# A change to a kernel

A Trainium2 kernel in Tile. Each change is traced through the code before it is run; then its result is given, and at the end why.

## The inputs

From the reference program:

~~~python
D_MODEL = 2048
BATCH = 1
SEQ = 256
DEPTH = 1
DEC_BATCH = 8
DEC_SEQ = 4
PAST_LEN = 2048
PAGE_SIZE = 128
N_META = 16
D_FF = 256 * ((8 * D_MODEL // 3 + 255) // 256)
W_POOL = D_MODEL // 2
W_SSM = D_MODEL // 2
POOL_WINDOWS = (2, 4, 8, 16)
N_POOL_GROUPS = len(POOL_WINDOWS)
POOL_GW = W_POOL // N_POOL_GROUPS
POOL_HIST = max(POOL_WINDOWS) - 1
SSM_GS = 16
N_SSM_GROUPS = W_SSM // SSM_GS
SSM_STATE = 64
W_IN = W_POOL + W_SSM + 2 * D_MODEL
RMS_EPS = 1e-6
kernel_name = "gated_pool_s5_macaron_decoder_step"
~~~

The reference program's inputs, by name, type and shape:

~~~text
x_prompt: float32 [1, 256, 2048]
x_sample: float32 [8, 4, 2048]
state_pool: float32 [1, 8, 15, 1024]
state_ssm_re: float32 [1, 8, 64, 64]
state_ssm_im: float32 [1, 8, 64, 64]
meta_tokens: float32 [16, 2048]
norm_ffn1: float32 [1, 2048]
ffn1_w_gate: float32 [1, 2048, 5632]
ffn1_w_up: float32 [1, 2048, 5632]
ffn1_w_down: float32 [1, 5632, 2048]
norm_mix: float32 [1, 2048]
w_in: float32 [1, 2048, 6144]
b_gate: float32 [1, 4096]
pool_w: float32 [1, 4, 256, 256]
pool_scale: float32 [1, 1024]
ssm_lambda_re: float32 [1, 64, 64]
ssm_lambda_im: float32 [1, 64, 64]
ssm_log_dt: float32 [1, 64]
ssm_b_re: float32 [1, 64, 64, 16]
ssm_b_im: float32 [1, 64, 64, 16]
ssm_c_re: float32 [1, 64, 16, 64]
ssm_c_im: float32 [1, 64, 16, 64]
ssm_d: float32 [1, 1024]
glu_w: float32 [1, 1024, 1024]
glu_b: float32 [1, 1024]
w_branch_a: float32 [1, 1024, 2048]
w_branch_b: float32 [1, 1024, 2048]
w_out: float32 [1, 2048, 2048]
norm_ffn2: float32 [1, 2048]
ffn2_w_gate: float32 [1, 2048, 5632]
ffn2_w_up: float32 [1, 2048, 5632]
ffn2_w_down: float32 [1, 5632, 2048]
final_norm: float32 [2048]
~~~

## The kernel

This version passes the check below. Parts that the changes do not touch are left out, as marked.

~~~python
import math
from contextlib import ExitStack
import concourse.bass as bass
import concourse.tile as tile
from concourse import mybir
from concourse.masks import make_identity
from concourse._compat import with_exitstack
F32 = mybir.dt.float32
F32R = mybir.dt.float32r
I32 = mybir.dt.int32
AF = mybir.ActivationFunctionType
ALU = mybir.AluOpType
PSUM = bass.MemoryType.PSUM
DRAM = bass.MemoryType.DRAM
P = 128
D = 2048
KD = D // P
DFF = 5632
NF = DFF // P
NMETA = 16
NPR = 256
NB = 8
NS = 4
NT = NMETA + NPR + NB * NS
NL = NT - NMETA
S0 = NMETA + NPR
EPS = 1e-6
FC = 4
KC = 4
AHEAD = 1
RAW = 4
SETRATE = 1.25
MIXRATE = 2.2
WP = 1024
KW = WP // P
HIST = 15
WINDOWS = (2, 4, 8, 16)
NJ = 32
JB = 2
# ... lines 40 to 45 stand in the diff
RSQRT_BITS = 1597463007.0 - 2147483648.0
TOK = [(0, 128), (128, 128), (256, 48)]
VROWS = {"norm_ffn1": (0, 16), "norm_mix": (16, 16), "norm_ffn2": (32, 16), "final_norm": (48, 16),
         "b_gate": (64, 32), "pool_scale": (96, 8), "ssm_d": (104, 8), "glu_b": (112, 8)}
def host_consts():
    import numpy as np
    c = np.zeros((P, NT + NTV + 2), np.float32)
    c[:, :NT] = 1.0
    c[:, 0] = 0.0
    c[:, S0:NT:NS] = 0.0
    c[:, NT:NT + 16] = np.arange(16)
    c[:, NT + 16:NT + NTV] = 16 * np.arange(NA)
    par = (np.arange(P) // 16) % 2
    c[:, NT + NTV] = par == 0
    c[:, NT + NTV + 1] = par == 1
    s = np.zeros((32, NT), np.float32)
    for b in range(NB):
        s[b, S0 + b * NS] = s[NB + b, S0 + b * NS] = 1.0
# ... lines 64 to 66 left out
def nm(g, s):
    g.uid += 1
    return f"{s}_{g.uid}"
def weight_order():
    def cols(name, c0, kd):
        return [(name, k0, KC, c0) for k0 in range(0, kd, KC)]
    def ffn_order(i):
        out = []
        down = lambda c: [(f"ffn{i}_w_down", c * FC, FC, q * 256) for q in range(8)]
        for p in range(NF // 2):
            out += cols(f"ffn{i}_w_gate", p * 256, KD) + cols(f"ffn{i}_w_up", p * 256, KD)
# ... lines 78 to 81 left out
    for p in range(KW // 2):
        out += cols("w_in", WP + p * 256, KD)
    for p in range(KW // 2):
        out += cols("w_in", p * 256, KD)
    out += [("pool_w", 0, 4, 0), ("pool_w", 4, 4, 0)]
    for p in range(KD // 2):
        out += cols("w_in", 2 * WP + p * 256, KD) + cols("w_branch_a", p * 256, KW)
    for p in range(KD // 2):
        out += cols("w_in", 2 * WP + D + p * 256, KD)
    for p in range(KW // 2):
        out += cols("glu_w", p * 256, KW)
    for p in range(KD // 2):
        out += cols("w_branch_b", p * 256, KW)
# ... lines 95 to 97 left out
class Weights:
# ... lines 99 to 103 left out
    def load(self):
# ... lines 105 to 107 left out
        name, k0, kk, c0 = self.order[i]
        if name == "pool_w":
            src = g.I[name][0].rearrange("g (k p) c -> p (g k) c", p=P)[:, k0:k0 + kk]
        else:
            src = g.I[name][0][k0 * P:(k0 + kk) * P, c0:c0 + 256].rearrange("(k p) c -> p k c", p=P)
        self.raw[i] = self.pool.tile([P, KC, 256], F32, tag="raw", name=nm(g, "raw"), bufs=RAW)
        g.nc.sync.dma_start(self.raw[i], src)
        self.loaded += 1
    def high(self):
        i = self.nhi
        if i < len(self.order):
            hi = self.pool.tile([P, KC, 256], F32R, tag="whi", name=nm(self.g, "whi"), bufs=AHEAD + 2)
            self.g.nc.scalar.copy(hi, self.raw[i])
            self.parts[i] = hi
            self.nhi += 1
    def low(self):
        i = self.nlo
        if i < len(self.order):
            raw, hi = self.raw.pop(i), self.parts[i]
            lo = self.pool.tile([P, KC, 256], F32R, tag="wlo", name=nm(self.g, "wlo"), bufs=AHEAD + 2)
# ... lines 128 to 130 left out
    def take(self, *key):
# ... lines 132 to 134 left out
        return self.parts.pop(i)
def setup(ctx, tc, I):
    g = Ctx()
    nc = tc.nc
    g.tc, g.nc, g.I = tc, nc, I
    g.uid = 0
    g.side, g.rate, g.owed, g.post, g.paused = None, 0, 0.0, [], False
    g.dram = ctx.enter_context(tc.tile_pool(name="dram", bufs=1, space=DRAM))
    g.const = ctx.enter_context(tc.tile_pool(name="const", bufs=1))
    g.w = Weights(g, ctx.enter_context(tc.tile_pool(name="wpool", bufs=2)))
    g.act = ctx.enter_context(tc.tile_pool(name="act", bufs=1))
    g.parts = {"X": (g.act, 2 * KD)}
    g.psum = ctx.enter_context(tc.tile_pool(name="psum", bufs=5, space=PSUM))
    g.psaux = ctx.enter_context(tc.tile_pool(name="psaux", bufs=3, space=PSUM))
    g.ident = g.const.tile([P, P], F32, name="ident")
    make_identity(nc, g.ident)
    g.ones = g.const.tile([P, P], F32, name="ones")
    nc.vector.memset(g.ones, 1.0)
    g.vec = g.const.tile([P, 120], F32, name="vec")
    g.hc = g.const.tile([P, NT + NTV + 2], F32, name="hc")
    g.isc = g.dram.tile([32, JB, NT], F32R, name="isc")
    return g
def load_vectors(g, pool):
    nc, I = g.nc, g.I
# ... lines 159 to 169 stand in the diff
def step(g):
    g.w.high()
    flush(g)
    g.w.low()
    g.w.load()
    g.owed += g.rate
    while g.owed >= 1.0:
        g.owed -= 1.0
        got = next(g.side, None) if g.side is not None else None
        if got is None:
            g.side = None
        if got == PAUSE:
            g.rate, g.owed, g.paused = 0, 0.0, True
def flush(g):
    post, g.post = g.post, []
    for f in post:
        f()
def drain(g):
    while g.side is not None:
        if next(g.side, None) is None:
            g.side = None
def mm3(g, ps, wh, wl, x, start, stop):
    mm = g.nc.tensor.matmul
    mm(ps, wh, x[0], start=start, stop=False)
    mm(ps, wh, x[1], start=False, stop=False)
    mm(ps, wl, x[0], start=False, stop=stop)
def bank(g, name, aux=False):
    return (g.psaux if aux else g.psum).tile([P, 512], F32, tag="ps", name=nm(g, name))
def part(g, which, n):
    pool, bufs = g.parts[which]
    return pool.tile([P, NT], F32R, tag=which, name=nm(g, which), bufs=bufs)[:, :n]
def split(g, src, n, which, scale=None):
    nc = g.nc
    hi, lo = part(g, which, n), part(g, which, n)
    if scale is None:
        nc.scalar.copy(hi, src)
        nc.vector.tensor_tensor(lo, src, hi.bitcast(F32), ALU.subtract)
    else:
        nc.scalar.activation(hi, src, AF.Copy, scale=scale)
        nc.vector.scalar_tensor_tensor(lo, src, scale, hi.bitcast(F32), ALU.mult, ALU.subtract)
    return hi, lo
def splits(g, srcs, n, which):
    nc = g.nc
    out = [(part(g, which, n), part(g, which, n)) for _ in srcs]
    for (hi, lo), src in zip(out, srcs):
        nc.scalar.copy(hi, src)
    for (hi, lo), src in zip(out, srcs):
        nc.vector.tensor_tensor(lo, src, hi.bitcast(F32), ALU.subtract)
    return out
class Norm:
    def __init__(self, g, gain, n, which):
        self.g, self.gain, self.n, self.which = g, gain, n, which
# ... lines 222 to 237 stand in the diff
    def square(self, xt):
        g, n, nc = self.g, self.n, self.g.nc
        if self.acc is None:
            self.acc = g.act.tile([P, NT], F32, tag="acc", name=nm(g, "acc"))[:, :n]
            nc.scalar.activation(self.acc, xt, AF.Square)
        else:
# ... lines 244 to 278 stand in the diff
                xn = pool.tile([P, NT], F32, tag="gs", name=nm(g, "xn"), bufs=2)[:, :n]
                nc.vector.scalar_tensor_tensor(xn, xt, vcol(g, self.gain, m), pr, ALU.mult, ALU.mult)
            if held is not None:
                nc.vector.tensor_tensor(held[1], held[2], held[0].bitcast(F32), ALU.subtract)
            if xt is not None:
# ... lines 284 to 300 stand in the diff
    nc, I = g.nc, g.I
# ... lines 302 to 325 stand in the diff
    for k0 in range(0, kd, KC):
        if before is not None:
            before(k0 // KC)
        wh, wl = g.w.take(name, k0, KC, c0)
        for kk in range(KC):
            k = k0 + kk
            for f in range(2):
                fs = slice(f * P, (f + 1) * P)
                mm3(g, ps[f], wh[:, kk, fs], wl[:, kk, fs], xs[k], k == 0, k == kd - 1)
        step(g)
    return ps
def ffn(g, pool, norm, i, hpart, done, before=None):
    nc, n = g.nc, norm.n
    h = []
    nchunk = NF // FC
# ... lines 341 to 346 stand in the diff
            for ps in pg:
                t = pool.tile([P, NT], F32, tag="gs", name=nm(g, "gs"), bufs=2)[:, :n]
                nc.vector.tensor_tensor(t, ps, norm.r, ALU.mult)
                nc.scalar.activation(t, t, AF.Silu)
                gs.append(t)
        g.post.append(gated)
        pu = proj(g, f"ffn{i}_w_up", p * 256, norm.x, n, KD)
        def upped():
            us = [pool.tile([P, NT], F32, tag="us", name=nm(g, "us"), bufs=2)[:, :n] for _ in range(2)]
            for f in range(2):
                nc.vector.tensor_tensor(us[f], pu[f], norm.r, ALU.mult)
            for f in range(2):
# ... lines 359 to 364 stand in the diff
    def down(c):
        for q in range(8):
            wh, wl = g.w.take(f"ffn{i}_w_down", c * FC, FC, q * 256)
            pss = []
            for dd in range(2):
                ds_ = slice(dd * P, (dd + 1) * P)
                ps = bank(g, "dn")[:, :n]
                for kk in range(FC):
                    mm3(g, ps, wh[:, kk, ds_], wl[:, kk, ds_], h[c * FC + kk], kk == 0, kk == FC - 1)
                pss.append(ps)
            def out(m=q * 2, pss=pss):
                for dd in range(2):
                    added(m + dd, pss[dd])
                if c == nchunk - 1:
                    done(m)
            step(g)
            g.post.append(out)
# ... lines 382 to 386 left out
def dexp(g, pool, dst, src):
    nc = g.nc
    shape = [P, NJ]
    a, n, q, rd = (pool.tile(shape, F32, tag=f"ex{i}", name=nm(g, "ex")) for i in range(4))
    ni = pool.tile(shape, I32, tag="exi", name=nm(g, "exi"))
    nc.vector.tensor_scalar(a, src, -100.0, 89.0, ALU.max, ALU.min)
# ... lines 393 to 402 left out
    nc.vector.tensor_tensor(dst, q, ni.bitcast(F32), ALU.mult)
def ssm_setup(g):
    nc, I, tc = g.nc, g.I, g.tc
    V = nc.vector
    tt, ts_, stt = V.tensor_tensor, V.tensor_scalar, V.scalar_tensor_tensor
    C = g.const
    g.rdec = C.tile([P, NJ], F32, name="rdec")
    g.clhs = [C.tile([P, NJ, 32], F32, name=f"clhs{i}") for i in range(3)]
    g.esc = [g.dram.tile([P, 3, JB, NT], F32, name=f"esc{b}") for b in range(NJ // JB)]
    g.bsc = [g.dram.tile([P, 3 * JB, P], F32R, name=f"bsc{b}") for b in range(NJ // JB)]
    tv = g.hc[:, NT:NT + NTV]
    with ExitStack() as cs_:
        sp = cs_.enter_context(tc.tile_pool(name="ssmset", bufs=1))
        T = lambda name, shape, **k: sp.tile(shape, F32, name=nm(g, name), tag=name, **k)
        pr = T("pr", [96, P])
# ... lines 418 to 421 left out
        for _ in range(3):
            yield 1
        V.tensor_copy(pr[64:96].rearrange("j (a p) -> j a p", a=2), ld[64:96].unsqueeze(2).to_broadcast([32, 2, 64]))
        ps = bank(g, "pt", aux=True)
# ... lines 426 to 429 left out
        dt, th, f, fh = T("dt", [P, NJ]), T("th", [P, NJ]), T("f", [P, NJ]), T("fh", [P, NJ])
# ... lines 431 to 444 left out
        lbr, lbi, cr, ci, dn, t0 = (T(f"l{i}", [P, NJ]) for i in range(6))
        nr = T("nr", [P, NJ])
        yield 1
        c1 = ExitStack()
        sp = c1.enter_context(tc.tile_pool(name="ssmtab", bufs=1))
        T = lambda name, shape, **k: sp.tile(shape, F32, name=nm(g, name), tag=name, **k)
# ... lines 451 to 501 left out
        for b in range(NJ // JB):
            ee = T("ee", [P, 3, JB, NT], bufs=2)
            e0 = T("e0", [P, JB, NT])
            t2 = T("e1", [P, JB, NT])
# ... lines 506 to 542 left out
        sp = cs_.enter_context(tc.tile_pool(name="ssmmat", bufs=1))
        T = lambda name, shape, **k: sp.tile(shape, F32, name=nm(g, name), tag=name, **k)
        h0 = [T(f"h0{i}", [P, NB, NJ]) for i in range(2)]
        for i, name in enumerate(("state_ssm_re", "state_ssm_im")):
            src = I[name][0].rearrange("b (j a) p -> (b j) (a p)", a=2)
# ... lines 548 to 570 left out
        SB = [P, NJ, 16]
        bb = [T(f"bb{i}", SB) for i in range(2)]
        for i, name in enumerate(("ssm_b_re", "ssm_b_im")):
            nc.gpsimd.dma_start(bb[i], I[name][0].rearrange("(j a) p c -> (a p) j c", a=2))
        bc = lambda t: t.unsqueeze(2).to_broadcast(SB)
        m1, m2 = T("q0", SB), T("q1", SB)
        bx = [T(f"q{i + 2}", SB) for i in range(3)]
# ... lines 578 to 587 left out
        cs = [T(f"cs{i}", [P, 8, 64]) for i in range(3)]
        for i, name in enumerate(("ssm_c_im", "ssm_c_re")):
            nc.gpsimd.dma_start(cs[2 - i], I[name][0].rearrange("(i g) c p -> (g c) i p", i=8))
        tt(cs[0], cs[1], cs[2], ALU.subtract)
        yield 1
        cx = [T(f"cx{i}", [P, 8, 2, 64]) for i in range(3)]
        for i in range(3):
            for a in range(2):
                ts_(cx[i][:, :, a], cs[i], g.hc[:, NT + NTV + a:NT + NTV + a + 1], None, ALU.mult)
                yield 1
        G = 4
        bds = {}
        def spread(h, i):
            if i == 0:
                bds[h] = T("bd", [P, G, 3, P], bufs=2)
                nc.gpsimd.memset(bds[h], 0.0)
            hj = slice(h * G, (h + 1) * G)
            bv = bds[h][:, :, i, :96].rearrange("p j (r a c) -> p j r a c", r=3, a=2)
            for a in range(2):
                for r in range(3):
                    nc.scalar.copy(bv[a * 64:(a + 1) * 64, :, r, a], bx[i][a * 64:(a + 1) * 64, hj])
            for r in range(2):
                nc.scalar.copy(bds[h][:, :, i, 96 + r * NB:96 + (r + 1) * NB], ah[i][:, :, hj].rearrange("p b j -> p j b"))
        def turned(h, q, jj, bl):
            ps = bank(g, "bt", aux=True)
            for i in range(3):
                nc.tensor.transpose(ps[:, i * P:(i + 1) * P], bds[h][:, q * JB + jj, i], g.ident)
# ... lines 615 to 621 stand in the diff
                    yield 1
            if h >= 1:
                for q in range(G // JB):
                    bl = sp.tile([P, 3 * JB, P], F32R, name=nm(g, "bl"), tag="bl", bufs=2)
                    for jj in range(JB):
# ... lines 627 to 639 stand in the diff
                for ii in range(4):
                    nc.tensor.transpose(ps[:, ii * P:(ii + 1) * P], cx[i][:, q * 4 + ii].rearrange("p a s -> p (a s)"), g.ident)
                nc.scalar.activation(g.clhs[i][:, q * 16:(q + 1) * 16].rearrange("p j c -> p (j c)"), ps,
                                     AF.Copy, scale=-1.0 if i == 1 else 1.0)
                yield 1
class Scan:
    def __init__(self, g, sp, usc, stk):
        self.g, self.sp, self.usc, self.up = g, sp, usc, stk
        self.st = g.mix.tile([P, 2, NB + 1, NJ], F32, name="states")
        self.stk = [sp.tile([P, JB, NT], F32R, name=f"stk{i}") for i in range(2)]
        for t in self.stk:
            g.nc.gpsimd.dma_start(t[96:], g.isc)
        self.sparts = []
        self.yps = {}
    def tile(self, name, bufs):
        return self.sp.tile([P, JB, NT], F32, tag=name, name=nm(self.g, name), bufs=bufs)
    def load(self, sb):
        g, sp, nc = self.g, self.sp, self.g.nc
        i, half = divmod(sb, 4 // JB)
        ee = sp.tile([P, 3, JB, NT], F32, tag="ee", name=nm(g, "ee"), bufs=2)
        bl = sp.tile([P, 3 * JB, P], F32R, tag="bl", name=nm(g, "bl"), bufs=1)
        nc.gpsimd.dma_start(self.stk[sb % 2][:96], self.up[i][half * JB:(half + 1) * JB].rearrange("j r t -> r j t"))
        nc.gpsimd.dma_start(bl, g.bsc[sb])
        nc.gpsimd.dma_start(ee, g.esc[sb])
        if half == 0:
            self.u = sp.tile([P, NL], F32, tag="u", name=nm(g, "u"), bufs=2)
            nc.gpsimd.dma_start(self.u, self.usc[i])
        return dict(ee=ee, bl=bl, bu={}, u=self.u)
    def into(self, sb, s, k):
        ri, jj = ((2, 0), (2, 1), (1, 0), (1, 1), (0, 0), (0, 1))[k]
        if jj == 0:
            s["bu"][ri] = self.tile("bu", BUFS)
        ps = bank(self.g, "bu", aux=True)[:, :NT]
        self.g.nc.tensor.matmul(ps, s["bl"][:, jj * 3 + ri], self.stk[sb % 2][:, jj], start=True, stop=True)
        self.g.nc.scalar.copy(s["bu"][ri][:, jj], ps)
    def outof(self, sb, s):
        g = self.g
        i, half = divmod(sb, 4 // JB)
        if half == 0:
            self.yps[i] = bank(g, "yps", aux=True)[:, :NL]
        for jj in range(JB):
            o = (half * JB + jj) * 32
            for k, h in enumerate((2, 1, 0)):
                g.nc.tensor.matmul(self.yps[i][o:o + 32], g.clhs[h][:, sb * JB + jj], s["k"][h][:, jj, NMETA:],
                                   start=k == 0, stop=k == 2)
    def act(self, i, u):
        g, nc = self.g, self.g.nc
        y = g.act.tile([P, NT], F32, tag="acc", name=nm(g, "gy"))[:, :NL]
# ... lines 688 to 692 left out
        nc.scalar.activation(w, w, AF.Sigmoid, scale=2.0 * 0.044715 * math.sqrt(2.0 / math.pi))
# ... lines 694 to 699 left out
        tt = nc.vector.tensor_tensor
# ... lines 701 to 707 left out
        for jj in range(JB):
# ... lines 709 to 730 left out
    def run(self):
        nb = NJ // JB
# ... lines 733 to 739 left out
        for sb in range(nb):
# ... lines 741 to 743 left out
            for n, row in enumerate(rows):
                row()
                if nxt is not None and 5 <= n < 11:
                    self.into(sb + 1, nxt, n - 5)
                if prev is not None and n == 3:
                    self.outof(sb - 1, prev)
                    if sb % (4 // JB) == 0:
                        acts = self.act((sb - 1) // (4 // JB), prev["u"])
                yield 1
                if acts is not None and n >= 6 and next(acts, None) is None:
# ... lines 754 to 758 left out
    def store(self, O, sp):
        g, nc = self.g, self.g.nc
        for ri in range(2):
            src = self.st[:, ri].rearrange("p k j -> p (k j)")
            sm = O[6 + ri][0].rearrange("b (j a) p -> (b j) (a p)", a=2)
            pm = O[4 + ri][0, 0].rearrange("(j a) p -> j (a p)", a=2)
            for c0, cn, dst in ((0, NJ, pm), (NJ, P, sm[0:P]), (NJ + P, P, sm[P:2 * P])):
                ps = bank(g, "so", aux=True)
                nc.tensor.transpose(ps[:cn, :P], src[:, c0:c0 + cn], g.ident)
                so = sp.tile([P, P], F32, tag="so", name=nm(g, "so"), bufs=2)
                nc.scalar.copy(so[:cn], ps[:cn, :P])
                nc.gpsimd.dma_start(dst, so[:cn])
                yield 1
class Pool:
    def __init__(self, g, O):
# ... lines 774 to 803 stand in the diff
            tt(s2[:, 2 * k - 1:S0], s[:, 2 * k - 1:S0], s[:, k - 1:S0 - k], ALU.add)
            tt(e2[:, :, 2 * k - 1:], es[:, :, 2 * k - 1:], es[:, :, k - 1:LE - k], ALU.add)
            s, es, k, a = s2, e2, 2 * k, a ^ 1
# ... lines 807 to 822 stand in the diff
    gsc = [g.dram.tile([P, NL], F32, name=f"gsc{m}") for m in range(KD)]
    usc, stks, merged = [], [], []
    Z = lambda: g.act.tile([P, NT], F32, tag="sq", name=nm(g, "z"), bufs=2)[:, :NL]
    def u_in(i, ps):
        u = Z_(i)
        nc.scalar.copy(u, ps[:, NMETA:])
        hi, lo = uparts[i % 2]
        nc.scalar.copy(hi, ps)
        nc.vector.tensor_tensor(lo, ps, hi.bitcast(F32), ALU.subtract)
        uk = g.dram.tile([P, NL], F32, name=nm(g, "usc"))
        nc.sync.dma_start(uk, u)
        stk = g.dram.tile([4, 96, NT], F32R, name=nm(g, "stk"))
        for k, x in enumerate((hi, lo, hi)):
            nc.gpsimd.dma_start(stk[:, k * 32:(k + 1) * 32], x)
        usc.append(uk)
        stks.append(stk)
    Z_ = lambda i: Z()
    def gate(ps, c):
        z = Z()
        nc.scalar.activation(z, ps, AF.Sigmoid, bias=vcol(g, "b_gate", c))
        return z
    with ExitStack() as cm:
        g.mix = cm.enter_context(g.tc.tile_pool(name="mix", bufs=1))
        with ExitStack() as cs:
            sp = cs.enter_context(g.tc.tile_pool(name="scan", bufs=1))
            scan = Scan(g, sp, usc, stks)
# ... lines 849 to 865 stand in the diff
                if q % 2 == 0:
                    wh, wl = g.w.take("pool_w", 2 * q, 4, 0)
                for f in range(2):
                    ps = bank(g, "pw")[:, :NL]
                    for k in range(2):
                        fs = slice(f * P, (f + 1) * P)
                        kk = 2 * (q % 2) + k
                        mm3(g, ps, wh[:, kk, fs], wl[:, kk, fs], dparts[2 * q + k], k == 0, k == 1)
                    g.post.append(lambda i=2 * q + f, ps=ps: aparts.append(
                        split(g, ps, NL, "Y", vcol(g, "pool_scale", i))))
                if q % 2:
                    step(g)
            for p in range(KD // 2):
                pg = proj(g, "w_in", 2 * WP + p * 256, live, NL, KD)
                z = []
                g.post.append(lambda: z.extend(gate(pg[f], 2 * p + f) for f in range(2)))
                pa = proj(g, "w_branch_a", p * 256, aparts, NL, KW)
# ... lines 883 to 886 left out
                g.post.append(gated)
            for p in range(KD // 2):
                pg = proj(g, "w_in", 2 * WP + D + p * 256, live, NL, KD)
                def gated(p=p, pg=pg):
                    for f in range(2):
                        nc.sync.dma_start(gsc[2 * p + f], gate(pg[f], KD + 2 * p + f))
                g.post.append(gated)
            flush(g)
            drain(g)
        mixb = cm.enter_context(g.tc.tile_pool(name="mixb", bufs=1))
        g.side, g.rate = scan.store(O, mixb), 0.5
        s2 = []
        for p in range(KW // 2):
            ps = proj(g, "glu_w", p * 256, scan.sparts, NL, KW)
            def glu(p=p, ps=ps):
                z, y = [Z() for _ in range(2)], [mixb.tile([P, NL], F32, tag="y", name=nm(g, "y"), bufs=2) for _ in range(2)]
                for f in range(2):
                    m = 2 * p + f
                    hi, lo = scan.sparts[m]
                    nc.scalar.activation(z[f], ps[f], AF.Sigmoid, bias=vcol(g, "glu_b", m))
# ... lines 907 to 909 left out
                s2.extend(splits(g, y, NL, "Y"))
            g.post.append(glu)
        for p in range(KD // 2):
            T = lambda name: mixb.tile([P, NL], F32, tag=name, name=nm(g, name), bufs=4)
            zm = []
            for f in range(2):
                z, ma = T("zb"), T("ma")
                nc.gpsimd.dma_start(z, gsc[2 * p + f])
                nc.gpsimd.dma_start(ma, msc[2 * p + f])
                zm.append((z, ma))
            ps = proj(g, "w_branch_b", p * 256, s2, NL, KW)
            def merge(ps=ps, zm=zm):
                for f, (z, ma) in enumerate(zm):
                    nc.vector.tensor_tensor(z, ps[f], z, ALU.mult)
                    nc.vector.tensor_tensor(z, z, ma, ALU.add)
                merged.extend(splits(g, [z for z, _ in zm], NL, "X"))
            g.post.append(merge)
        flush(g)
    return merged
# ... lines 929 to 975 stand in the diff
    g = setup(ctx, tc, I)
    nc = g.nc
    n1 = Norm(g, "norm_ffn1", NT, "X")
    n2 = Norm(g, "norm_mix", NT, "X")
    xsc = [g.dram.tile([P, NL], F32, name=f"xsc{m}") for m in range(KD)]
    with ExitStack() as c1:
        xpool = c1.enter_context(tc.tile_pool(name="xp1", bufs=1))
        fpool = c1.enter_context(tc.tile_pool(name="ffn1", bufs=1))
        g.parts["H"] = (fpool, 4 * FC)
# ... lines 985 to 995 stand in the diff
        g.w.load()
        def before(c):
            if c == 0:
                fetch(2)
# ... lines 1000 to 1026 stand in the diff
        n3 = Norm(g, "norm_ffn2", NL, "Y")
        g.x = [xpool.tile([P, NT], F32, tag="x", name=f"xx{m}", bufs=KD) for m in range(KD)]
        for m in range(KD):
            nc.gpsimd.dma_start(g.x[m][:, NMETA:], xsc[m])
        for p in range(KD // 2):
            ps = proj(g, "w_out", p * 256, merged, NL, KD)
            def out(p=p, ps=ps):
                xs = [g.x[2 * p + f][:, NMETA:] for f in range(2)]
                for f in range(2):
                    nc.vector.tensor_tensor(xs[f], ps[f], xs[f], ALU.add)
                n3.add(xs)
            g.post.append(out)
        done, close = final(g, c2, O)
        ffn(g, fpool, n3, 2, "X", done)
        flush(g)
        flush(g)
        close()
INS = ["x_prompt", "x_sample", "state_pool", "state_ssm_re", "state_ssm_im", "meta_tokens",
       "norm_ffn1", "ffn1_w_gate", "ffn1_w_up", "ffn1_w_down", "norm_mix", "w_in", "b_gate", "pool_w",
       "pool_scale", "ssm_lambda_re", "ssm_lambda_im", "ssm_log_dt", "ssm_b_re", "ssm_b_im", "ssm_c_re",
       "ssm_c_im", "ssm_d", "glu_w", "glu_b", "w_branch_a", "w_branch_b", "w_out", "norm_ffn2",
       "ffn2_w_gate", "ffn2_w_up", "ffn2_w_down", "final_norm"]
OUTS = [(1, NPR, D), (NB, NS, D), (1, 1, HIST, WP), (1, NB, HIST, WP),
        (1, 1, 64, 64), (1, 1, 64, 64), (1, NB, 64, 64), (1, NB, 64, 64)]
def kernel(**inputs):
# ... lines 1052 to 1057 left out
    I = {n: nc.dram_tensor(f"in_{n}", a.shape, mybir.dt.from_np(a.dtype), kind="ExternalInput").ap()
         for n, a in arrays.items()}
    O = [nc.dram_tensor(f"out_{i}", s, F32, kind="ExternalOutput").ap() for i, s in enumerate(OUTS)]
    with tile.TileContext(nc) as tc, ExitStack() as ctx:
        body(ctx, tc, I, O)
    r = run_bass_kernel_spmd(nc, [{f"in_{n}": a for n, a in arrays.items()}], core_ids=[0])
    return tuple(r.results[0][f"out_{i}"] for i in range(len(OUTS)))
~~~

## The check

Each version is built for the chip and then run in the instruction-level simulator with its race detector on. The run must end, and the outputs must be finite and agree with the reference within bounds. A version can fail by a data race, a semaphore race, a deadlock, NaN or inf, wrong values, a read of memory that it has not written, or a refusal by the build. The simulator fills memory that was never written with NaN and refuses most reads of bytes that still belong to an earlier tile. Tile gives a tile its slot at its first write; tiles of one tag take their slots in the order in which the code first writes them, while other ready work may be reordered; a deadlock over slots is found when the kernel is built.

## Change 1, to the kernel above

~~~diff
--- before.py
+++ after.py
@@ -40,6 +40,8 @@
 NA = S0 // 16
 NTV = 16 + NA
 PAUSE = 2
+FILL = 3
+LAG = 6
 BUFS = 6
 KUFS = 6
 MAGIC = 12582912.0
@@ -159,11 +161,13 @@
     vr = pool.tile([P, P], F32, name="vr")
     for name, (r0, n) in VROWS.items():
         src = I[name] if name == "final_norm" else I[name][0]
-        nc.scalar.dma_start(vr[r0:r0 + n], src.rearrange("(k p) -> k p", p=P))
-    ps = bank(g, "vt", aux=True)
-    nc.tensor.transpose(ps[:, :120], vr[:120], g.ident[:120, :120])
-    nc.vector.tensor_copy(g.vec, ps[:, :120])
+        nc.gpsimd.dma_start(vr[r0:r0 + n], src.rearrange("(k p) -> k p", p=P))
     nc.gpsimd.dma_start(g.hc, I["consts"])
+    def turn(r0, n):
+        ps = bank(g, "vt", aux=True)
+        nc.tensor.transpose(ps[:, :n], vr[:n], g.ident[:n, :n])
+        nc.vector.tensor_copy(g.vec[:, r0:n], ps[:, r0:n])
+    return turn
 def vcol(g, name, i):
     c = VROWS[name][0] + i
     return g.vec[:, c:c + 1]
@@ -222,16 +226,18 @@
         self.x = []
         self.acc = None
         self.sqs = []
-        self.r = None
-    def add(self, xts, add=None):
+        self.ss = self.r = None
+        self.toks = [(0, P), (P, P), (n - P, P)]
+    def add(self, xts, squares=True):
         g, n, nc = self.g, self.n, self.g.nc
         new = [(part(g, self.which, n), part(g, self.which, n)) for _ in xts]
         gain = [vcol(g, self.gain, len(self.x) + i) for i in range(len(xts))]
         for (hi, lo), xt, c in zip(new, xts, gain):
             nc.scalar.activation(hi, xt, AF.Copy, scale=c)
-        self.summed(add)
-        for xt in xts:
-            self.square(xt)
+        if squares:
+            self.summed()
+            for xt in xts:
+                self.square(xt)
         for (hi, lo), xt, c in zip(new, xts, gain):
             nc.vector.scalar_tensor_tensor(lo, xt, c, hi.bitcast(F32), ALU.mult, ALU.subtract)
         self.x.extend(new)
@@ -244,35 +250,40 @@
             sq = g.act.tile([P, NT], F32, tag="sq", name=nm(g, "sq"), bufs=2)[:, :n]
             nc.scalar.activation(sq, xt, AF.Square)
             self.sqs.append(sq)
-    def summed(self, add=None):
+    def summed(self):
         for sq in self.sqs:
-            (add or self.g.nc.vector.tensor_tensor)(self.acc, self.acc, sq, ALU.add)
+            self.g.nc.vector.tensor_tensor(self.acc, self.acc, sq, ALU.add)
         self.sqs.clear()
-    def toks(self):
-        return [(0, P), (P, P), (self.n - P, P)]
-    def inverse(self, meanwhile=None):
+    def inverse(self):
         g, nc = self.g, self.g.nc
-        self.summed()
-        ps = bank(g, "ss", aux=True)
-        for i, (t0, tn) in enumerate(self.toks()):
-            nc.tensor.matmul(ps[:, 2 * i:2 * i + 2], self.acc[:, t0:t0 + tn], g.ones[:, :2], start=True, stop=True)
         y = g.act.tile([P, 3], F32, tag="rt", name=nm(g, "rt"))
-        rsqrt(g, y, ps[:, 0:6:2], [P, 3])
-        dg = g.act.tile([P, 3, P], F32, tag="dg", name=nm(g, "dg"))
-        nc.vector.tensor_tensor(dg, g.ident.unsqueeze(1).to_broadcast([P, 3, P]),
-                                y.unsqueeze(2).to_broadcast([P, 3, P]), ALU.mult)
-        if meanwhile is not None:
-            meanwhile()
+        if self.ss is None:
+            self.summed()
+            ps = bank(g, "ss", aux=True)
+            for i, (t0, tn) in enumerate(self.toks):
+                nc.tensor.matmul(ps[:, 2 * i:2 * i + 2], self.acc[:, t0:t0 + tn], g.ones[:, :2], start=True, stop=True)
+            rsqrt(g, y, ps[:, 0:6:2], [P, 3])
+        else:
+            nc.vector.tensor_reduce(y, self.ss, mybir.AxisListType.X, ALU.add)
+            rsqrt(g, y, y, [P, 3])
+        return y
+    def begin(self):
+        g = self.g
+        y = self.inverse()
+        self.dg = g.act.tile([P, 3, P], F32, tag="dg", name=nm(g, "dg"))
+        g.nc.vector.tensor_tensor(self.dg, g.ident.unsqueeze(1).to_broadcast([P, 3, P]),
+                                  y.unsqueeze(2).to_broadcast([P, 3, P]), ALU.mult)
+    def spread(self):
+        g = self.g
         pr = bank(g, "rb", aux=True)
-        for i, (t0, tn) in enumerate(self.toks()):
-            nc.tensor.matmul(pr[:, t0:t0 + tn], g.ones, dg[:, i], start=True, stop=True)
+        for i, (t0, tn) in enumerate(self.toks):
+            g.nc.tensor.matmul(pr[:, t0:t0 + tn], g.ones, self.dg[:, i, :tn], start=True, stop=True)
         return pr[:, :self.n]
     def finish(self):
         self.r = self.g.act.tile([P, NT], F32, tag="rs_y", name=nm(self.g, "rs_y"), bufs=1)[:, :self.n]
-        self.g.nc.vector.tensor_copy(self.r, self.inverse())
-    def scaled(self, xts, pool, meanwhile):
+        self.g.nc.vector.tensor_copy(self.r, self.spread())
+    def scaled(self, xts, pool, pr):
         g, n, nc = self.g, self.n, self.g.nc
-        pr = self.inverse(meanwhile)
         held = None
         for m, xt in enumerate(list(xts) + [None]):
             if xt is not None:
@@ -284,17 +295,18 @@
                 held = part(g, self.which, n), part(g, self.which, n), xn
                 nc.scalar.copy(held[0], xn)
                 self.x.append(held[:2])
+                yield 1
 def rsqrt(g, y, src, shape):
     V = g.nc.vector
-    v, t = (g.act.tile(shape, F32, tag=f"rv{i}", name=nm(g, "rv")) for i in range(2))
+    v, h, t = (g.act.tile(shape, F32, tag=f"rv{i}", name=nm(g, "rv")) for i in range(3))
     q = g.act.tile(shape, I32, tag="rq", name=nm(g, "rq"))
     V.tensor_scalar(v, src, 1.0 / D, EPS, ALU.mult, ALU.add)
+    V.tensor_scalar(h, src, 0.5 / D, 0.5 * EPS, ALU.mult, ALU.add)
     V.tensor_scalar(q, v.bitcast(I32), -0.5, RSQRT_BITS, ALU.mult, ALU.add)
-    V.tensor_scalar(v, v, 0.5, None, ALU.mult)
     cur = q.bitcast(F32)
     for _ in range(3):
         V.tensor_tensor(t, cur, cur, ALU.mult)
-        V.tensor_tensor(t, t, v, ALU.mult)
+        V.tensor_tensor(t, t, h, ALU.mult)
         V.scalar_tensor_tensor(y, t, 1.5, cur, ALU.subtract, ALU.mult)
         cur = y
 def load_x(g, tp, norm):
@@ -302,24 +314,35 @@
     xp = I["x_prompt"][0]
     xs = I["x_sample"].rearrange("b s d -> (b s) d")
     Q = KC * P
+    NQ = D // Q
     tks = []
+    norm.ss = tp.tile([P, 3, NQ], F32, name="ss")
+    nc.vector.memset(norm.ss, 1.0)
+    rest = NT - 2 * P
+    norm.toks = [(0, P), (P, P), (2 * P, rest)]
     def fetch(c):
         cs = slice(c * Q, (c + 1) * Q)
         tk = [tp.tile([P, Q], F32, tag=f"tok{i}", name=nm(g, "tok"), bufs=2) for i in range(3)]
-        nc.sync.dma_start(tk[0][0:NMETA], I["meta_tokens"][:, cs])
-        nc.sync.dma_start(tk[0][NMETA:P], xp[0:P - NMETA, cs])
+        nc.sync.dma_start(tk[0][NMETA:], xp[0:P - NMETA, cs])
+        nc.sync.dma_start(tk[0][:NMETA], I["meta_tokens"][:, cs])
         nc.sync.dma_start(tk[1], xp[P - NMETA:2 * P - NMETA, cs])
-        nc.sync.dma_start(tk[2][0:NMETA], xp[2 * P - NMETA:NPR, cs])
-        nc.sync.dma_start(tk[2][NMETA:48], xs[:, cs])
+        nc.sync.dma_start(tk[2][:NMETA], xp[2 * P - NMETA:, cs])
+        nc.sync.dma_start(tk[2][NMETA:rest], xs[:, cs])
         tks.append(tk)
     def turn(c):
+        tk = tks[c]
+        pss = []
         for f in range(KC):
-            m = c * KC + f
-            ps = bank(g, "tx", aux=True)
-            for i, (t0, tn) in enumerate(TOK):
-                nc.tensor.transpose(ps[:, t0:t0 + tn], tks[c][i][:tn, f * P:(f + 1) * P], g.ident[:tn, :tn])
-            norm.add([ps[:, :NT]], nc.gpsimd.tensor_tensor)
-            nc.vector.tensor_copy(g.x[m], ps[:, :NT])
+            ps = bank(g, "tx", aux=f % 4 != 3)
+            for t, (t0, tn) in zip(tk, norm.toks):
+                nc.tensor.transpose(ps[:, t0:t0 + tn], t[:tn, f * P:(f + 1) * P], g.ident[:tn, :tn])
+            pss.append(ps[:, :NT])
+            norm.add([pss[f]], False)
+            nc.vector.tensor_copy(g.x[c * KC + f], pss[f])
+        for i, t in enumerate(tk):
+            tn = P if i < 2 else rest
+            sq = tp.tile([P, Q], F32, tag="sqt", name=nm(g, "sqt"), bufs=1)
+            nc.scalar.activation(sq[:tn], t[:tn], AF.Square, accum_out=norm.ss[:tn, i, c:c + 1])
     return fetch, turn
 def proj(g, name, c0, xs, n, kd, before=None):
     ps = [bank(g, "pj")[:, :n] for _ in range(2)]
@@ -341,6 +364,8 @@
     def gate_up(p):
         gs = []
         pg = proj(g, f"ffn{i}_w_gate", p * 256, norm.x, n, KD, before if p == 0 else None)
+        if p == 0:
+            norm.begin()
         def gated():
             if norm.r is None:
                 norm.finish()
@@ -359,6 +384,8 @@
                 nc.vector.tensor_tensor(us[f], us[f], gs[f], ALU.mult)
             h.extend(splits(g, us, n, hpart))
         g.post.append(upped)
+        if p == 0 and before is not None:
+            g.started()
     def added(m, ps):
         xm = g.x[m][:, NT - n:]
         nc.vector.scalar_tensor_tensor(xm, ps, 0.5, xm, ALU.mult, ALU.add)
@@ -615,7 +642,15 @@
             b3 = bl[:, jj * 3:jj * 3 + 3].rearrange("p i s -> p (i s)")
             nc.scalar.copy(b3, ps[:, :3 * P])
             tt(b3[64:96 + NB], ps[64:96 + NB, :3 * P], b3[64:96 + NB].bitcast(F32), ALU.subtract)
+        ind = T("ind", [32, NT])
+        nc.gpsimd.dma_start(ind, I["starts"])
+        indr = sp.tile([32, JB, NT], F32R, name="indr")
         for h in range(NJ // G + 1):
+            if h == NJ // G:
+                for jj in range(JB):
+                    nc.vector.tensor_copy(indr[:, jj], ind)
+                nc.gpsimd.dma_start(g.isc, indr)
+                yield PAUSE
             if h < NJ // G:
                 for i in range(3):
                     spread(h, i)
@@ -627,13 +662,6 @@
                         turned(h - 1, q, jj, bl)
                         yield 1
                     nc.gpsimd.dma_start(g.bsc[(h - 1) * (G // JB) + q], bl)
-        ind = T("ind", [32, NT])
-        nc.gpsimd.dma_start(ind, I["starts"])
-        indr = sp.tile([32, JB, NT], F32R, name="indr")
-        for jj in range(JB):
-            nc.vector.tensor_copy(indr[:, jj], ind)
-        nc.gpsimd.dma_start(g.isc, indr)
-        yield PAUSE
         for i in range(3):
             for q in range(2):
                 ps = bank(g, "ct", aux=True)
@@ -774,30 +802,37 @@
         self.g, self.O = g, O
         pool, bufs = g.parts["Y"]
         T = lambda: pool.tile([P, NT], F32, tag="Y", name=nm(g, "pt"), bufs=bufs)
-        self.u, self.d = T(), T()
+        self.u, self.d = [T(), T()], T()
         self.s = [T(), T()]
         LE = HIST + NS
         cut = lambda t, k: t[:, k * NB * LE:(k + 1) * NB * LE].rearrange("p (b t) -> p b t", t=LE)
         t1, t2 = T(), T()
-        self.e, self.f = cut(t1, 0), [cut(t1, 1), cut(t2, 0)]
+        self.e, self.f = [cut(t1, 0), cut(t1, 1)], [cut(t2, 0), cut(t2, 1)]
         self.LE = LE
-        self.hist = {}
-    def fetch(self, i):
+    def fetch(self, p):
         g = self.g
-        h = g.mix.tile([NB * HIST, P], F32, tag="hist", name=nm(g, "hist"), bufs=2)
-        g.nc.gpsimd.dma_start(h, g.I["state_pool"][0].rearrange("b t w -> (b t) w")[:, i * P:(i + 1) * P])
-        self.hist[i] = h
-    def tile(self, i, ps):
-        g, nc, O = self.g, self.g.nc, self.O
-        tt, stt = nc.vector.tensor_tensor, nc.vector.scalar_tensor_tensor
-        w = WINDOWS[i // 2]
-        u, d, LE = self.u, self.d[:, :NL], self.LE
+        self.hist = g.mix.tile([NB * HIST, 2 * P], F32, tag="hist", name=nm(g, "hist"), bufs=1)
+        src = g.I["state_pool"][0].rearrange("b t w -> (b t) w")
+        g.nc.gpsimd.dma_start(self.hist, src[:, p * 2 * P:(p + 1) * 2 * P])
+    def turn(self, p):
+        g, n = self.g, NB * HIST
         th = bank(g, "ph", aux=True)
-        nc.tensor.transpose(th[:, :NB * HIST], self.hist.pop(i), g.ident[:NB * HIST, :NB * HIST])
-        nc.scalar.copy(u, ps)
-        e = self.e
-        nc.scalar.copy(e[:, :, :HIST], th[:, :NB * HIST].rearrange("p (b t) -> p b t", t=HIST))
-        nc.scalar.copy(e[:, :, HIST:], ps[:, S0:].rearrange("p (b s) -> p b s", s=NS))
+        for f in range(2):
+            g.nc.tensor.transpose(th[:, f * n:(f + 1) * n], self.hist[:, f * P:(f + 1) * P], g.ident[:n, :n])
+        for f in range(2):
+            g.nc.scalar.copy(self.e[f][:, :, :HIST], th[:, f * n:(f + 1) * n].rearrange("p (b t) -> p b t", t=HIST))
+    def tiles(self, p, pss, out):
+        g, nc = self.g, self.g.nc
+        for u, e, ps in zip(self.u, self.e, pss):
+            nc.scalar.copy(u, ps)
+            nc.scalar.copy(e[:, :, HIST:], ps[:, S0:].rearrange("p (b s) -> p b s", s=NS))
+        for f in range(2):
+            out.append(self.means(WINDOWS[p], self.u[f], self.e[f]))
+        g.post.append(lambda: self.keep(p))
+    def means(self, w, u, e):
+        g, LE = self.g, self.LE
+        tt, stt = g.nc.vector.tensor_tensor, g.nc.vector.scalar_tensor_tensor
+        d = self.d[:, :NL]
         s, es, k, a = u, e, 1, 0
         while k < w:
             s2, e2 = self.s[a], self.f[a]
@@ -807,16 +842,19 @@
         stt(d[:, :NPR], s[:, NMETA:S0], 1.0 / w, u[:, NMETA:S0], ALU.mult, ALU.subtract)
         stt(d[:, NPR:].rearrange("p (b s) -> p b s", s=NS), es[:, :, HIST:], 1.0 / w, e[:, :, HIST:],
             ALU.mult, ALU.subtract)
+        return split(g, d, NL, "Y")
+    def keep(self, p):
+        g, nc, O = self.g, self.g.nc, self.O
+        nt = NT - (S0 - HIST)
         tp = bank(g, "po", aux=True)
-        nt = NT - (S0 - HIST)
-        nc.tensor.transpose(tp[:nt, :P], u[:, S0 - HIST:], g.ident)
-        up = g.mix.tile([nt, P], F32, tag="up", name=nm(g, "up"), bufs=2)
-        nc.scalar.copy(up, tp[:nt, :P])
-        cs = slice(i * P, (i + 1) * P)
+        for f in range(2):
+            nc.tensor.transpose(tp[:nt, f * P:(f + 1) * P], self.u[f][:, S0 - HIST:], g.ident)
+        up = g.mix.tile([nt, 2 * P], F32, tag="up", name=nm(g, "up"), bufs=1)
+        nc.scalar.copy(up, tp[:nt, :2 * P])
+        cs = slice(p * 2 * P, (p + 1) * 2 * P)
         nc.gpsimd.dma_start(O[2][0, 0, :, cs], up[:HIST])
         nc.gpsimd.dma_start(O[3][0, :, HIST - NS:, cs], up[HIST:])
-        return split(g, d, NL, "Y")
-def mixer(g, norm, O):
+def mixer(g, norm, O, ps0):
     nc = g.nc
     live = [(a[:, NMETA:], b[:, NMETA:]) for a, b in norm.x]
     msc = [g.dram.tile([P, NL], F32, name=f"msc{m}") for m in range(KD)]
@@ -849,17 +887,16 @@
             pool = Pool(g, O)
             uparts = [(part(g, "Y", NT), part(g, "Y", NT)) for _ in range(2)]
             for p in range(KW // 2):
-                ps = proj(g, "w_in", WP + p * 256, norm.x, NT, KD)
+                ps = proj(g, "w_in", WP + p * 256, norm.x, NT, KD) if p else ps0
                 g.post += [lambda i=2 * p + f, q=ps[f]: u_in(i, q) for f in range(2)]
                 if p == 0:
                     g.side, g.rate = scan.run(), MIXRATE
-                    g.owed = -2 * MIXRATE
+                    g.owed = -LAG * MIXRATE
             dparts, aparts = [], []
             for p in range(KW // 2):
-                for f in range(2):
-                    pool.fetch(2 * p + f)
-                ps = proj(g, "w_in", p * 256, norm.x, NT, KD)
-                g.post += [lambda i=2 * p + f, q=ps[f]: dparts.append(pool.tile(i, q)) for f in range(2)]
+                pool.fetch(p)
+                ps = proj(g, "w_in", p * 256, norm.x, NT, KD, lambda c, p=p: pool.turn(p) if c == 3 else None)
+                g.post.append(lambda p=p, ps=ps: pool.tiles(p, ps, dparts))
             flush(g)
             nc.gpsimd.dma_start(O[3][0, :, :HIST - NS], g.I["state_pool"][0, :, NS:])
             for q in range(4):
@@ -929,47 +966,50 @@
 def final(g, ctx, O):
     nc = g.nc
     yp = ctx.enter_context(g.tc.tile_pool(name="yout", bufs=1))
-    toks = ((0, P), (P, P), (2 * P, NB * NS))
-    ys = [yp.tile([tn, D], F32, name=f"y{i}") for i, (t0, tn) in enumerate(toks)]
     norm = Norm(g, "final_norm", NL, "Y")
+    toks = norm.toks
+    ys = [yp.tile([P, D], F32, name=f"y{i}") for i in range(3)]
     held = []
     def turn(m, four):
+        pss = []
         for i, (t0, tn) in enumerate(toks):
             ps = bank(g, "ty", aux=True)
             for q in range(4):
-                nc.tensor.transpose(ps[:tn, q * P:(q + 1) * P], four[q][:, t0:t0 + tn], g.ident)
-            eng = nc.scalar.copy if i == 0 else nc.vector.tensor_copy
-            eng(ys[i][:, m * P:(m + 4) * P], ps[:tn])
+                nc.tensor.transpose(ps[:, q * P:(q + 1) * P], four[q][:, t0:t0 + tn], g.ident)
+            pss.append(ps)
+        return pss
+    def keep(m, four):
+        for i, ps in enumerate(turn(m, four)):
+            eng = nc.vector.tensor_copy if i == 1 else nc.scalar.copy
+            eng(ys[i][:, m * P:(m + 4) * P], ps)
     def done(m):
         norm.summed()
         for k in (m, m + 1):
-            xm = g.x[k][:, NMETA:]
-            norm.square(xm)
+            norm.square(g.x[k][:, NMETA:])
+        for k in (m, m + 1):
             xg = yp.tile([P, NL], F32, tag="xg", name=nm(g, "xg"), bufs=8)
-            nc.scalar.activation(xg, xm, AF.Copy, scale=vcol(g, "final_norm", k))
+            nc.scalar.activation(xg, g.x[k][:, NMETA:], AF.Copy, scale=vcol(g, "final_norm", k))
             held.append(xg)
-        if m % 4 == 2:
-            g.post.append(lambda four=list(held): turn(m - 2, four))
+        if m % 4 == 2 and m < KD - 2:
+            g.post.append(lambda four=list(held): keep(m - 2, four))
             held.clear()
     def close():
         norm.summed()
-        ss = yp.tile([P, 3], F32, name="ssq")
-        nc.vector.memset(ss, 1.0)
-        ps = bank(g, "ssq", aux=True)
-        for i, (t0, tn) in enumerate(toks):
-            nc.tensor.matmul(ps[:tn, 2 * i:2 * i + 2], norm.acc[:, t0:t0 + tn], g.ones[:, :2], start=True, stop=True)
-            nc.vector.tensor_copy(ss[:tn, i:i + 1], ps[:tn, 2 * i:2 * i + 1])
-        r = yp.tile([P, 3], F32, name="fr")
-        rsqrt(g, r, ss, [P, 3])
+        r = norm.inverse()
+        pss = turn(KD - 4, held)
+        c1 = (KD - 4) * P
+        cut = NPR + NB * NS - 2 * P
         dst = (O[0][0, 0:P], O[0][0, P:2 * P], O[1].rearrange("b s d -> (b s) d"))
-        for i, (t0, tn) in enumerate(toks):
-            for q in range(2):
-                y = ys[i][:, q * 1024:(q + 1) * 1024]
-                if q == 0:
-                    nc.vector.tensor_scalar(y, y, r[:tn, i:i + 1], None, ALU.mult)
+        own = (0, 0, P - cut)
+        scale = ((nc.vector, 0), (nc.scalar, 1), (nc.vector, 2))
+        for eng, i in scale:
+            for y, src, cols in ((ys[i][:, :c1], ys[i][:, :c1], slice(0, c1)),
+                                 (ys[i][:, c1:], pss[i], slice(c1, D))):
+                if eng is nc.vector:
+                    nc.vector.tensor_scalar(y, src, r[:, i:i + 1], None, ALU.mult)
                 else:
-                    nc.scalar.activation(y, y, AF.Copy, scale=r[:tn, i:i + 1])
-                nc.sync.dma_start(dst[i][:, q * 1024:(q + 1) * 1024], y)
+                    nc.scalar.activation(y, src, AF.Copy, scale=r[:, i:i + 1])
+                (nc.sync if i != 1 else nc.scalar).dma_start(dst[i][:, cols], y[own[i]:])
     return done, close
 def body(ctx, tc, I, O):
     ctx.enter_context(tc.manual_schedule())
@@ -985,11 +1025,14 @@
         g.x = [xpool.tile([P, NT], F32, tag="x", name=f"x{m}", bufs=KD) for m in range(KD)]
         ct = ExitStack()
         tp = ct.enter_context(tc.tile_pool(name="tok", bufs=1))
-        load_vectors(g, tp)
+        warm = tp.tile([P, 1], F32, name="warm")
+        nc.scalar.activation(warm, g.ones[:, :1], AF.Silu)
         fetch, turn = load_x(g, tp, n1)
         fetch(0)
         g.w.load()
         fetch(1)
+        vturn = load_vectors(g, tp)
+        vturn(0, 16)
         turn(0)
         g.w.high()
         g.w.low()
@@ -1000,27 +1043,37 @@
                 g.w.load()
                 fetch(3)
                 g.w.load()
+                turn(1)
                 g.w.high()
                 g.w.low()
-            if c + 1 < 4:
+            elif c + 1 < 4:
                 turn(c + 1)
             if c == 3:
-                ct.close()
-                g.side, g.rate = ssm_setup(g), SETRATE
+                vturn(16, 120)
+        def started():
+            ct.close()
+            g.side, g.rate = ssm_setup(g), SETRATE
         def done(m):
             n2.summed()
             for k in (m, m + 1):
                 n2.square(g.x[k])
                 nc.gpsimd.dma_start(xsc[k], g.x[k][:, NMETA:])
+        g.started = started
         ffn(g, fpool, n1, 1, "H", done, before)
         flush(g)
         g.rate = 0
         while not g.paused and next(g.side) != PAUSE:
             pass
-        n2.scaled(g.x, fpool, lambda: drain(g))
+        for _ in range(FILL):
+            next(g.side)
+        n2.begin()
+        drain(g)
+        pr = n2.spread()
+        more = n2.scaled(g.x, fpool, pr)
+        ps0 = proj(g, "w_in", WP, n2.x, NT, KD, lambda c: [next(more, None) for _ in range(2 * KC if c == 0 else KC)])
     ypool = ctx.enter_context(tc.tile_pool(name="acty", bufs=1))
     g.parts["Y"] = (ypool, 2 * KD)
-    merged = mixer(g, n2, O)
+    merged = mixer(g, n2, O, ps0)
     with ExitStack() as c2:
         xpool = c2.enter_context(tc.tile_pool(name="xp2", bufs=1))
         fpool = c2.enter_context(tc.tile_pool(name="ffn2", bufs=1))
~~~

### Trace

1. The diff, in its order:
   - Constants `FILL = 3` and `LAG = 6`.
   - `load_vectors`: loads on gpsimd, and a returned `turn(r0, n)` that fills `g.vec[:, r0:n]`.
   - `Norm`: `ss`, a `toks` list, and `inverse` split into `begin` and `spread` (tags rt, dg, aux banks). `scaled` becomes a generator.
   - `rsqrt`: new tile `h`, so tags rv0 to rv2.
   - `load_x`: sums of squares by `accum_out` into `ss`; one of four tx banks moves to `g.psum`; new tag sqt.
   - `ffn`: calls `norm.begin()` and `g.started()`.
   - `ssm_setup`: `isc` store and `PAUSE` move into trip h = 8.
   - `Pool`: works in pairs, with two `u`, two `e`, wider hist and up.
   - `mixer`: takes `ps0`; scan lag is 6 steps.
   - `final`: full 128-row tiles, last four columns scaled straight from PSUM.
   - `body`: new order, `started`, first w_in projection inside c1.

2. Vectors. `vturn(0, 16)` transposes `vr[:16]`, the norm_ffn1 rows, into vec columns 0..15. `turn(0..3)` uses gains 0..15 only. `vturn(16, 120)` runs at c = 3, before `started` closes the pool that holds `vr`. VROWS covers rows 0..119 without a gap (64, 96, 104, 112, then 120). Columns 16 and up are first read after that: norm_mix in `scaled`, the others in the mixer or later. Closed.

3. Token loading. NT = 304, rest = 48. tk[0] gets meta rows 0..15 and xp 0..111; tk[1] xp 112..239; tk[2] xp 240..255 and 32 sample rows, 48 in all. Transposes and squares read `[:tn]` or `[:48]`, so nothing unwritten is read. Fetches 2 and 3 reuse slots of fetches 0 and 1. Fetch 3 sits in the sync queue ahead of a weight load; could `turn(1)` need that load? It needs only tok 1, vec and banks, and it precedes the `high` that might read a later raw. No cycle.

4. Is `ss` complete at `begin`? memset gives 1.0; accum_out writes [:tn, i, c] for c = 0..3. For i = 2, rows 48..127 keep 1.0 and sum to 4, finite. `spread` uses `dg[:, 2, :48]`, whose nonzeros lie in rows below 48, and writes pr[:, 256:304]. All turns precede `norm.begin()`, which follows the p = 0 gate projection; `finish` runs in a later flush, and `started` comes after the up projection. The `ss` read is therefore issued before its pool closes.

5. `rsqrt(g, y, y, ...)` aliases source and result. v and h are both taken before y is written, and the seed is in q. Sign: the seed is negative; three factors (t - 1.5) give +, -, +. h = 0.5·(src/D + EPS), as t needs. Correct.

6. Banks. A turn uses three aux banks and one main. The aux tiles free after each f's ACT and DVE reads, already issued. The projection holds two of five main banks. Enough. ACT and DVE share a bank, but Tile serializes same-bank pairs of two engines within a tensor.

7. The pause. At h = 8, `ind` and `indr` are written, `isc` is stored, then `PAUSE`. Afterwards q = 0,1 and jj = 0,1 give four yields, so three `next` calls for FILL cannot exhaust the generator. If PAUSE came inside `step`, `g.paused` is True and the loop is skipped. `drain` finishes the rest, closing its pools before c1 ends. `isc` and `bsc` are written before Scan reads them.

8. Generator and projection. `scaled` yields 16 times; its 17th call writes the last lo. Calls: 8 at c = 0, then 4, 4, 4, total 20. After c = 0: hi 0..7, lo 0..6, and the chunk reads 0..3. After c = 1: lo 0..10, reads 4..7. After c = 2: lo 0..14, reads 8..11. At c = 3 lo 15 is written before reads of 12..15. `xs` is the same list that `scaled` appends to. `gs` with two slots holds xn and its predecessor. pr holds one aux bank with no side work left.

9. `ps0` keeps two main banks until `u_in`, which is flushed in the first step of p = 1. That projection holds two more; four of five. w_in at WP is first in the printed w_in order, so `take` agrees with the moved call. The scan starts later (owed = -13.2, first above 1 on the seventh step), after `u_in` for tiles 0 and 1. Later lists are only more likely to be present.

10. Pool indexes. LE = 19, NB·LE = 152, so two cuts fill 304 exactly; e0, e1, f0, f1 are disjoint. hist is [120, 256]; th takes columns 0..239. `turn(p)` runs before chunk 3, after `tiles(p-1)` was flushed at chunk 0's step and `keep(p-1)` at chunk 1's. So e is not replaced early, nor u before `keep`. nt = 47: up[:15] and up[15:] are 15 and 32 rows. WINDOWS[p] equals the former WINDOWS[i // 2].

11. Can the extra Y tile deadlock 32 slots? Pool 7, uparts 4, dparts 16: 27 at most before scan parts. uparts finish early in the pool phase, leaving 23. With the greater lag few scan parts exist by then (their count depends on lines left out), and 9 slots remain. The first eight aparts are split after the matmuls reading dparts 0..7 are issued. Pool's own tiles end after `keep(3)` in that same flush. Later, aparts plus all scan parts is 32 at most, then s2 plus scan parts is 32. No cycle shows.

12. Final. NL = 288, toks (0,128), (128,128), (160,128). For i = 2, cut = 32 and own = 96, so y[96:] is tokens 256..287, 32 rows for O[1]. `keep` runs at m = 2, 6, 10 on columns 0..1535; held has 12..15 at close. `turn` needs three aux banks: the ss bank is freed by rsqrt's reads, issued earlier. PSUM sources are read by VectorE and ScalarE only, legal for both. Each output column is written once.

13. n3 and n2 spread with overlapping third ranges (160..287, 176..303): start=True matmuls on one engine; the Trainium skill says matmuls complete in program order and first_mm overwrites, and the values agree. `dg` and `acc` are reused only after their readers.

14. Space: sqt adds 2 KiB in the tok pool, closed before the setup pools open, whose ee alone is 14 KiB; hist and up keep their bytes (one double-width tile for two). Riskiest access: the lo of x[15] in `ps0`, closed by the 17th `next` in `before(3)`, ahead of the chunk's matmuls. The forecast is a pass.

Verdict before the run: it passes the check (chance of passing: 85 in 100).

### Result

The version passed the check.

## Why change 1 passed

A near version failed with a data race:

~~~text
PsumBankConflict: PSUM bank conflict (core 0): PE WRITE(tx_9_158) and the earlier PE WRITE(tx_9_158) both use PSUM bank 7, partitions 0-31, and nothing orders them: the earlier instruction is PE instruction #4 and engine PE is only synchronized with PE instructions through #0. PSUM collision: two Tensor Engine matmuls from different row tiles (stationary operands at SBUF partitions 0 and 32, tiling mode 32x128) write the same PSUM bank quadrant (partitions 0-127 and 0-127) without ordering. The PE array runs different row tiles of one tiling mode concurrently; on trn2 this is NRT error 1004 (PSUM_COLLISION) at 4 or more fp32 columns per matmul and silently wrong sums at 1-2 columns.
[cut]
~~~

From that version to this one:

~~~diff
--- before.py
+++ after.py
@@ -319,24 +319,22 @@
     norm.ss = tp.tile([P, 3, NQ], F32, name="ss")
     nc.vector.memset(norm.ss, 1.0)
-    norm.toks = [(NMETA, P), (NMETA + P, P), (S0, NB * NS)]
-    rest = NB * NS + NMETA
+    rest = NT - 2 * P
+    norm.toks = [(0, P), (P, P), (2 * P, rest)]
     def fetch(c):
         cs = slice(c * Q, (c + 1) * Q)
         tk = [tp.tile([P, Q], F32, tag=f"tok{i}", name=nm(g, "tok"), bufs=2) for i in range(3)]
-        nc.sync.dma_start(tk[0], xp[0:P, cs])
-        nc.sync.dma_start(tk[1], xp[P:2 * P, cs])
-        nc.sync.dma_start(tk[2][:NB * NS], xs[:, cs])
-        nc.sync.dma_start(tk[2][NB * NS:rest], I["meta_tokens"][:, cs])
+        nc.sync.dma_start(tk[0][NMETA:], xp[0:P - NMETA, cs])
+        nc.sync.dma_start(tk[0][:NMETA], I["meta_tokens"][:, cs])
+        nc.sync.dma_start(tk[1], xp[P - NMETA:2 * P - NMETA, cs])
+        nc.sync.dma_start(tk[2][:NMETA], xp[2 * P - NMETA:, cs])
+        nc.sync.dma_start(tk[2][NMETA:rest], xs[:, cs])
         tks.append(tk)
     def turn(c):
         tk = tks[c]
-        place = [(tk[0], 0, P, NMETA), (tk[1], 0, P, NMETA + P), (tk[2], 0, NB * NS, S0),
-                 (tk[2], NB * NS, NMETA, 0)]
         pss = []
         for f in range(KC):
             ps = bank(g, "tx", aux=f % 4 != 3)
-            for t, r0, rn, c0 in place:
-                nc.tensor.transpose(ps[:, c0:c0 + rn], t[r0:r0 + rn, f * P:(f + 1) * P],
-                                    g.ident[r0:r0 + rn, r0:r0 + rn])
+            for t, (t0, tn) in zip(tk, norm.toks):
+                nc.tensor.transpose(ps[:, t0:t0 + tn], t[:tn, f * P:(f + 1) * P], g.ident[:tn, :tn])
             pss.append(ps[:, :NT])
             norm.add([pss[f]], False)
~~~

The easiest place to break is the packing of several transposes into one PSUM bank in `load_x.turn`: four in the near version, three in this one. TensorE writes to one bank quadrant from different row tiles of one tiling mode are not ordered by the queue. The rule comes from the message and from the Trainium skill's PSUM page: different row tiles of one tiling mode may not write one bank × quadrant together.

The passing version sets `norm.toks = [(0, P), (P, P), (2 * P, rest)]` with `rest = NT - 2 * P` = 48, and transposes `t[:tn, ...]`. All three transposes into a bank read operands that start at partition 0: 128, 128 and 48 rows. No second row tile exists. The DMAs place the meta rows at the front of `tk[0]`, so token order already matches the columns.

The near version put the 16 meta rows at `tk[2][NB * NS:rest]`, partitions 32 to 47. Its `place` list then issued a 32-row transpose from partition 0 and a 16-row one from partition 32, both into the same `ps`. The message names stationary operands at partitions 0 and 32, mode 32x128, tile `tx_9_158`, bank 7. These two entries are the only ones that fit, though the columns are not named. Their columns differ (`S0` onward and 0 to 15), but the conflict is per bank and quadrant.

On a chip. No chip run of this version is shown, and a pass in the simulator leaves that open.

The trace in hindsight. The forecast was right. Its reasons miss the row-tile hazard: step 3 checks rows written and slots, step 6 counts banks and pairs ACT with DVE, and neither asks at which partition each transpose operand starts. Step 3's `[:48]` holds the protecting fact without using it.

Step 7 is false where it says that `ind` is written at h = 8: the diff issues the load of `ind` before the loop over h, and only `indr` and the store to `isc` belong to that trip. The order still holds.

Step 11 is right that Pool's own tiles end after `keep(3)` in the flush that splits the first eight aparts: `tiles(3)` runs in the `flush(g)` after the loop and appends `keep(3)` to the new `g.post`, so it runs at the next flush, in the `step(g)` after q = 1, ahead of the first four splits (eight tiles) queued there.

Step 11's slot count rests partly on left-out scan lines. The pass settles that the build finds no slot deadlock there.

To carry over. When a change packs several transposes or matmuls into one PSUM bank, check the start partition and row count of each stationary operand: small operands starting at 0 and 32 are different row tiles, and in one tiling mode the TensorE queue does not order their writes to one bank quadrant, even to disjoint columns.
